# MoE item gathers: token numbers from one, and empty slots skipped by a bounds-checked indirect DMA inside the pair loop

A Trainium2 kernel in raw Bass, reviewed for correctness before it was run.

## The reference

~~~python
import jax, jax.numpy as jnp
from jax import lax
import numpy as np
D_MODEL = 1024
BATCH = 1
SEQ = 512
DEPTH = 1
HEAD_DIM = 64
SWA_Q_HEADS = 8
SWA_KV_HEADS = 2
SWA_WINDOW = 128
FOX_HEADS = 8
BLOCK = 128
ROPE_THETA = 10000.0
N_EXPERTS = 32
TOP_K = 4
D_FF_EXPERT = D_MODEL
SWIGLU_LIMIT = 7.0
SWIGLU_ALPHA = 1.702
EPS = 1e-6
NEG = -1e30
ATTN_SCALE = HEAD_DIM ** -0.5
SWA_Q_W = SWA_Q_HEADS * HEAD_DIM
SWA_KV_W = SWA_KV_HEADS * HEAD_DIM
FOX_W = FOX_HEADS * HEAD_DIM
IN_SPLITS = (SWA_Q_W, SWA_KV_W, SWA_KV_W, FOX_W, FOX_W, FOX_W, FOX_HEADS, 2 * D_MODEL)
IN_W = SWA_Q_W + 2 * SWA_KV_W + 3 * FOX_W + FOX_HEADS + 2 * D_MODEL
kernel_name = "hybrid_swa_sink_fox_moe_block"
def rms_norm(x, g):
    xf = x.astype(jnp.float32)
    y = xf * lax.rsqrt(jnp.mean(xf * xf, axis=-1, keepdims=True) + EPS)
    return (y * g.astype(jnp.float32)).astype(x.dtype)
def rope(x, positions):
    half = HEAD_DIM // 2
    inv = ROPE_THETA ** (-jnp.arange(half, dtype=jnp.float32) / half)
    ang = positions.astype(jnp.float32)[..., None] * inv
    cos = jnp.cos(ang)[:, :, None, :]
    sin = jnp.sin(ang)[:, :, None, :]
    xf = x.astype(jnp.float32)
    x1, x2 = xf[..., :half], xf[..., half:]
    return jnp.concatenate([x1 * cos - x2 * sin, x2 * cos + x1 * sin], axis=-1).astype(x.dtype)
def split_cols(p):
    idx, acc = [], 0
    for w in IN_SPLITS[:-1]:
        acc += w
        idx.append(acc)
    return jnp.split(p, idx, axis=-1)
def swa_sink_attention(q, k, v, sinks):
    B, S = q.shape[0], q.shape[1]
    nb = S // BLOCK
    G = SWA_Q_HEADS // SWA_KV_HEADS
    qb = q.reshape(B, nb, BLOCK, SWA_KV_HEADS, G, HEAD_DIM)
    kb = k.reshape(B, nb, BLOCK, SWA_KV_HEADS, HEAD_DIM)
    vb = v.reshape(B, nb, BLOCK, SWA_KV_HEADS, HEAD_DIM)
    def with_prev(t):
        prev = jnp.pad(t[:, :-1], ((0, 0), (1, 0), (0, 0), (0, 0), (0, 0)))
        return jnp.concatenate([prev, t], axis=2)
    kk, vv = with_prev(kb), with_prev(vb)
    s = jnp.einsum('bnqhgd,bnkhd->bnhgqk', qb, kk).astype(jnp.float32) * ATTN_SCALE
    qi = jnp.arange(BLOCK)[:, None]
    kj = jnp.arange(2 * BLOCK)[None, :]
    delta = qi + BLOCK - kj
    blk = jnp.arange(nb)[:, None, None]
    valid = (delta >= 0) & (delta < SWA_WINDOW) & (blk * BLOCK + kj - BLOCK >= 0)
    s = jnp.where(valid[None, :, None, None], s, NEG)
    sink = sinks.astype(jnp.float32).reshape(1, 1, SWA_KV_HEADS, G, 1, 1)
    m = jnp.maximum(jnp.max(s, axis=-1, keepdims=True), sink)
    p = jnp.exp(s - m)
    p = p / (jnp.sum(p, axis=-1, keepdims=True) + jnp.exp(sink - m))
    o = jnp.einsum('bnhgqk,bnkhd->bnqhgd', p.astype(v.dtype), vv)
    return o.reshape(B, S, SWA_Q_W)
def forgetting_attention(q, k, v, log_f):
    B, S = q.shape[0], q.shape[1]
    nb = S // BLOCK
    c = jnp.cumsum(log_f, axis=1).transpose(0, 2, 1)
    qb = q.reshape(B, nb, BLOCK, FOX_HEADS, HEAD_DIM).transpose(1, 0, 2, 3, 4)
    cq = c.reshape(B, FOX_HEADS, nb, BLOCK).transpose(2, 0, 1, 3)
    k_pos = jnp.arange(S)
    def block(args):
        q_blk, c_blk, n = args
        s = jnp.einsum('bqhd,bkhd->bhqk', q_blk, k).astype(jnp.float32) * ATTN_SCALE
        s = s + c_blk[..., None] - c[:, :, None, :]
        q_pos = n * BLOCK + jnp.arange(BLOCK)
        s = jnp.where((k_pos[None, :] <= q_pos[:, None])[None, None], s, NEG)
        p = jax.nn.softmax(s, axis=-1).astype(v.dtype)
        return jnp.einsum('bhqk,bkhd->bqhd', p, v)
    o = lax.map(block, (qb, cq, jnp.arange(nb)))
    return o.transpose(1, 0, 2, 3, 4).reshape(B, S, FOX_W)
def moe_ffn(h, w_router, b_router, w_gate_up, b_gate_up, w_down, b_down):
    B, S, D = h.shape
    N = B * S
    t = h.reshape(N, D)
    logits = (t @ w_router).astype(jnp.float32) + b_router.astype(jnp.float32)
    top_val, top_idx = lax.top_k(logits, TOP_K)
    gate = jax.nn.softmax(top_val, axis=-1)
    e_flat = top_idx.reshape(-1).astype(jnp.int32)
    tok_flat = jnp.repeat(jnp.arange(N, dtype=jnp.int32), TOP_K)
    w_flat = gate.reshape(-1)
    order = jnp.argsort(e_flat)
    e_sorted = e_flat[order]
    counts = jnp.zeros((N_EXPERTS,), jnp.int32).at[e_flat].add(1)
    padded = (counts + BLOCK - 1) // BLOCK * BLOCK
    pad_end = jnp.cumsum(padded)
    pad_start = pad_end - padded
    grp_start = jnp.cumsum(counts) - counts
    rank = jnp.arange(N * TOP_K, dtype=jnp.int32) - grp_start[e_sorted]
    dest = pad_start[e_sorted] + rank
    cap = N * TOP_K + N_EXPERTS * BLOCK
    n_blk = cap // BLOCK
    row_tok = jnp.full((cap,), N, jnp.int32).at[dest].set(tok_flat[order])
    row_w = jnp.zeros((cap,), jnp.float32).at[dest].set(w_flat[order])
    blk_expert = jnp.minimum(jnp.searchsorted(pad_end, jnp.arange(n_blk, dtype=jnp.int32) * BLOCK, side='right'),
                             N_EXPERTS - 1).astype(jnp.int32)
    t_pad = jnp.concatenate([t, jnp.zeros((1, D), t.dtype)], axis=0)
    xin = t_pad[row_tok].reshape(n_blk, BLOCK, D)
    def expert_block(args):
        xb, e = args
        gu = xb @ w_gate_up[e] + b_gate_up[e]
        g, u = gu[:, :D_FF_EXPERT], gu[:, D_FF_EXPERT:]
        g = jnp.minimum(g, SWIGLU_LIMIT)
        u = jnp.clip(u, -SWIGLU_LIMIT, SWIGLU_LIMIT)
        a = (u + 1.0) * (g * jax.nn.sigmoid(SWIGLU_ALPHA * g))
        return a @ w_down[e] + b_down[e]
    yb = lax.map(expert_block, (xin, blk_expert)).reshape(cap, D)
    y = jax.ops.segment_sum(yb * row_w[:, None].astype(yb.dtype), row_tok, num_segments=N + 1)[:N]
    return y.reshape(B, S, D)
def hybrid_layer(x, positions, norm1_g, w_in, b_forget, b_gate, q_norm_swa, k_norm_swa, sinks,
                 q_norm_fox, k_norm_fox, w_o_swa, w_o_fox, w_out, norm2_g, w_router, b_router,
                 w_gate_up, b_gate_up, w_down, b_down):
    B, S, D = x.shape
    h = rms_norm(x, norm1_g)
    proj = h @ w_in
    qa, ka, va, qf, kf, vf, fl, gl = split_cols(proj)
    qa = rope(rms_norm(qa.reshape(B, S, SWA_Q_HEADS, HEAD_DIM), q_norm_swa), positions)
    ka = rope(rms_norm(ka.reshape(B, S, SWA_KV_HEADS, HEAD_DIM), k_norm_swa), positions)
    va = va.reshape(B, S, SWA_KV_HEADS, HEAD_DIM)
    out_a = swa_sink_attention(qa, ka, va, sinks)
    qf = rms_norm(qf.reshape(B, S, FOX_HEADS, HEAD_DIM), q_norm_fox)
    kf = rms_norm(kf.reshape(B, S, FOX_HEADS, HEAD_DIM), k_norm_fox)
    vf = vf.reshape(B, S, FOX_HEADS, HEAD_DIM)
    log_f = jax.nn.log_sigmoid((fl + b_forget).astype(jnp.float32))
    out_b = forgetting_attention(qf, kf, vf, log_f)
    gates = jax.nn.sigmoid(gl + b_gate)
    g_a, g_b = gates[..., :D_MODEL], gates[..., D_MODEL:]
    merged = g_a * (out_a @ w_o_swa) + g_b * (out_b @ w_o_fox)
    x = x + merged @ w_out
    h2 = rms_norm(x, norm2_g)
    return x + moe_ffn(h2, w_router, b_router, w_gate_up, b_gate_up, w_down, b_down)
def setup_inputs(seed: int = 0) -> dict:
    key = jax.random.key(seed)
    ks = jax.random.split(key, 24)
    f32 = jnp.float32
    def nrm(k, shape, scale):
        return jax.random.normal(k, shape, f32) * scale
    L = DEPTH
    return {
        "x": nrm(ks[0], (BATCH, SEQ, D_MODEL), 1.0),
        "positions": (jnp.arange(SEQ, dtype=jnp.int32)[None, :]
                      + jax.random.randint(ks[1], (BATCH, 1), 0, 4096, dtype=jnp.int32)),
        "norm1_g": 1.0 + nrm(ks[2], (L, D_MODEL), 0.02),
        "w_in": nrm(ks[3], (L, D_MODEL, IN_W), D_MODEL ** -0.5),
        "b_forget": 3.0 + nrm(ks[4], (L, FOX_HEADS), 0.5),
        "b_gate": nrm(ks[5], (L, 2 * D_MODEL), 0.02),
        "q_norm_swa": 1.0 + nrm(ks[6], (L, HEAD_DIM), 0.02),
        "k_norm_swa": 1.0 + nrm(ks[7], (L, HEAD_DIM), 0.02),
        "sinks": nrm(ks[8], (L, SWA_Q_HEADS), 0.5),
        "q_norm_fox": 1.0 + nrm(ks[9], (L, HEAD_DIM), 0.02),
        "k_norm_fox": 1.0 + nrm(ks[10], (L, HEAD_DIM), 0.02),
        "w_o_swa": nrm(ks[11], (L, SWA_Q_W, D_MODEL), SWA_Q_W ** -0.5),
        "w_o_fox": nrm(ks[12], (L, FOX_W, D_MODEL), FOX_W ** -0.5),
        "w_out": nrm(ks[13], (L, D_MODEL, D_MODEL), D_MODEL ** -0.5),
        "norm2_g": 1.0 + nrm(ks[14], (L, D_MODEL), 0.02),
        "w_router": nrm(ks[15], (L, D_MODEL, N_EXPERTS), D_MODEL ** -0.5),
        "b_router": nrm(ks[16], (L, N_EXPERTS), 0.01),
        "w_gate_up": nrm(ks[17], (L, N_EXPERTS, D_MODEL, 2 * D_FF_EXPERT), D_MODEL ** -0.5),
        "b_gate_up": nrm(ks[18], (L, N_EXPERTS, 2 * D_FF_EXPERT), 0.01),
        "w_down": nrm(ks[19], (L, N_EXPERTS, D_FF_EXPERT, D_MODEL), D_FF_EXPERT ** -0.5),
        "b_down": nrm(ks[20], (L, N_EXPERTS, D_MODEL), 0.01),
    }
def reference(x, positions, norm1_g, w_in, b_forget, b_gate, q_norm_swa, k_norm_swa, sinks,
              q_norm_fox, k_norm_fox, w_o_swa, w_o_fox, w_out, norm2_g, w_router, b_router,
              w_gate_up, b_gate_up, w_down, b_down):
    for l in range(DEPTH):
        x = hybrid_layer(x, positions, norm1_g[l], w_in[l], b_forget[l], b_gate[l],
                         q_norm_swa[l], k_norm_swa[l], sinks[l], q_norm_fox[l], k_norm_fox[l],
                         w_o_swa[l], w_o_fox[l], w_out[l], norm2_g[l], w_router[l], b_router[l],
                         w_gate_up[l], b_gate_up[l], w_down[l], b_down[l])
    return x
_drawn_inputs = setup_inputs
def setup_inputs(seed=0):
    import zlib
    import numpy as np
    out = dict(_drawn_inputs(seed))
    spreads = {}
    factors = {'b_gate': 4.408,
     'q_norm_swa': 3.457,
     'k_norm_swa': 3.969,
     'sinks': 31.057,
     'k_norm_fox': 3.563,
     'b_gate_up': 8.0,
     'b_down': 8.0}
    for name, (base, spread) in spreads.items():
        noise = np.random.default_rng([zlib.crc32(name.encode()), seed]).standard_normal(out[name].shape)
        drawn = base * np.exp(spread * noise) if base else spread * noise
        out[name] = __import__('jax').numpy.asarray(drawn.astype(out[name].dtype))
    for name, factor in factors.items():
        out[name] = (out[name] * factor).astype(out[name].dtype)
    return out
~~~

## The kernel before

This version passed the check below.

Parts that the change does not touch are left out, as marked.

~~~python
from contextlib import ExitStack
import numpy as np
import concourse.bass as bass
from concourse import mybir
F32 = mybir.dt.float32
F32R = mybir.dt.float32r
BF16 = mybir.dt.bfloat16
I32 = mybir.dt.int32
ALU = mybir.AluOpType
ACT = mybir.ActivationFunctionType
AX = mybir.AxisListType
P = 128
HD = 64
ROPE_THETA = 10000.0
TOP_K = 4
LIMIT = 7.0
ALPHA = 1.702
EPS = 1e-6
NEG = -1e30
SCALE = HD ** -0.5
GW = 256
GROUP = 32
N_GROUPS = 3
SLOTS = GROUP * N_GROUPS
MAGIC = 12582912.0
TWO_PI = 2.0 * np.pi
C1 = 6.28125
C2 = float(np.float32(np.floor((TWO_PI - C1) * 2 ** 21) / 2 ** 21))
C3 = float(np.float32(TWO_PI - C1 - C2))
def bc(ap, axis, n):
    new = ap.unsqueeze(axis)
    shape = list(new.shape)
    shape[axis] = n
    return new.broadcast_to(shape)
def hybrid_block(nc, x, positions, norm1_g, w_in, b_forget, b_gate, q_norm_swa, k_norm_swa, sinks,
                 q_norm_fox, k_norm_fox, w_o_swa, w_o_fox, w_out, norm2_g, w_router, b_router,
                 w_gate_up, b_gate_up, w_down, b_down, out):
    T, D = x.shape[1:]
    NB, KD = T // P, D // P
    HF = b_forget.shape[1]
    HQ = sinks.shape[1]
    QW, FW = HQ * HD, HF * HD
    KV = (w_in.shape[2] - QW - 3 * FW - HF - 2 * D) // (2 * HD)
    KVW = KV * HD
    QKV = QW + 2 * KVW + 3 * FW
    E, F = w_gate_up.shape[1], w_down.shape[2]
    F2 = 2 * F
    assert (NB, KD, HQ, HF, KV, E, F, QKV) == (4, 8, 8, 8, 2, 32, 1024, 2304)
    KA, VA, QF = QW, QW + KVW, QW + 2 * KVW
    KF, VF = QF + FW, QF + 2 * FW
    FL, GATE = QKV, QKV + HF
    SWA_H, FOX_H = HQ + KV, 2 * HF
    N_QKV, N_GATE, N_O, N_OUT = QKV // GW, 2 * D // GW, D // GW, D // GW
    N_WIDE = N_QKV // 2
    QKV_OUT = N_WIDE + N_QKV % 2
    KH = KD // 2
    G_GATE, G_O = N_QKV, N_QKV + N_GATE
    G_OUT = G_O + N_O
    G_END = G_OUT + N_OUT
    SMALL, N_SMALL = 2 * GROUP, E // 2
    MAX_EXTRA = T * TOP_K // SMALL - 1
    LEVELS = -(-T // SMALL) - 1
    ITEMS = 2 * E + 2
    PAIRS = E // 2 - 1
    MAX_PAIRS = PAIRS + -(-MAX_EXTRA // 2)
# ... lines 66 to 70 left out
    with ExitStack() as ctx:
# ... lines 72 to 91 left out
        K = 1024
# ... lines 93 to 135 left out
        r2.rewind()
        xg = r2.put("xg", [SLOTS, D])
        xT = r2.put("xT", [P, KD, SLOTS])
        aT = r2.put("aT", [P, KD, SLOTS])
        y_at = r2.at
        y_hi = [r2.put(f"y_hi{n}", [P, D // 2], F32R) for n in range(3)]
# ... lines 142 to 162 left out
        HN = SWA_H + FOX_H
# ... lines 164 to 171 left out
        tok_i = const.put("tok_i", [P, NB], I32)
        tok_f = const.put("tok_f", [P, NB])
        minus_b = const.put("minus_b", [P, P], BF16)
        levels = const.put("levels", [P, LEVELS])
# ... lines 176 to 181 left out
        above = const.put("above", [P, 3])
        zeros = const.put("zeros", [P, E])
        place_rank = const.put("place_rank", [E, E])
        ekey_row = const.put("ekey_row", [E, E])
# ... lines 186 to 216 left out
        ssq_g = const.put("ssq_g", [P, N_OUT, NB])
        b_dn = [in_place_of("upto", "b_dn0", [P, D // 2]), in_place_of("c_rows", "b_dn1", [P, D // 2])]
        gateT = in_place_of("hs_sum", "gateT", [P, P])
        lg = in_place_of("mask_b", "lg", [P, NB, E])
        r_gt = in_place_of("iota_i", "r_gt", [P, NB, E])
        r_eq = in_place_of("g_sw", "r_eq", [P, NB, E])
        r_in = in_place_of("mx", "r_in", [P, NB, E])
        r_ex = in_place_of("den", "r_ex", [P, NB, E])
        put_even, put_even_b = in_place_of("upto", "put_even", [P, T], F32R), in_place_of("c_rows", "put_even_b", [P, T], F32R)
        put_odd = in_place_of("w_rt", "put_odd", [P, T], F32R)
        token_of = in_place_of("lgT", "token_of", [P, T])
        row_tab = r2.put("row_tab", [P, NB, E, 5], BF16)
        row_now = r2.put("row_now", [P, NB, 5], BF16)
        slot_tab = r2.put("slot_tab", [P, NB, E])
        experts = r2.put("experts", [1, ITEMS], I32)
        pairs = r2.put("pairs", [1, 1], I32)
        idx_g = r2.put("idx_g", [SLOTS, 1], I32)
        row_f = r2.put("row_f", [P, 2])
        put_row = r2.put("put_row", [P, 3])
        row_all = r2.put("row_all", [P, ITEMS, 2])
        slot_of = r2.put("slot_of", [P, 2, P])
        assert r2.at <= r2.start + 28 * K, r2.at - r2.start
        r2.at = y_at
        top8 = r2.put("top8", [P, NB, 8])
        need = r2.put("need", [P, NB])
        zsum = r2.put("zsum", [P, NB])
        sel_b = r2.put("sel_b", [P, NB, E], BF16)
        sign_b = r2.put("sign_b", [P, NB, E], BF16)
        slot_i = r2.put("slot_i", [P, 2, P], I32)
        token_i = r2.put("token_i", [P, T], I32)
        cnt = r2.put("cnt", [P, E])
        ext = r2.put("ext", [P, E])
        ext_in = r2.put("ext_in", [P, E])
        ext_ex = r2.put("ext_ex", [P, E])
        over = r2.put("over", [P, E, LEVELS])
        passed = r2.put("passed", [E, E])
        own = r2.put("own", [E, E])
# ... lines 254 to 266 left out
        pairs_f = r2.put("pairs_f", [1, 1])
        sel_f = r2.put("sel_f", [P, NB, SLOTS])
        assert r2.at <= y_end
        r2.rewind(28 * K)
# ... lines 271 to 273 left out
        dn_odd0 = r1.put("dn_odd0", [P, 4 * D])
        act_gu = r1.put("act_gu", [P, 2 * KD, SLOTS])
        act_g, act_u = act_gu[:, 0:KD, :], act_gu[:, KD:, :]
        act_s = r1.put("act_s", [P, KD, SLOTS])
        gate_all = r1.put("gate_all", [P, ITEMS, 2])
        xT_odd = r1.put("xT_odd", [P, KD, 2 * GROUP])
        ps = ctx.enter_context(nc.psum_tensor("ps", [P, 8, 512], F32))
        SUM_STEPS = (1, 3, 5, 6)
        SUM_BANKS = slice(6, 8)
        LAST_BANKS = (slice(0, 2), slice(2, 4), slice(6, 8), slice(4, 6))
        BIAS_BANKS = (4, 5, 6, 7)
        xT_a = ps[:, 6, 0:5 * SLOTS].rearrange("p (k s) -> p k s", k=5)
        xT_b = ps[:, 7, 0:3 * SLOTS].rearrange("p (k s) -> p k s", k=3)
        list_v = ps[:, 3, 0:10].rearrange("p (a n) -> p a n", a=2)
        cnt_col, order_row, big_ps = ps[0:E, 4, 64:65], ps[0:1, 0, 0:E], ps[:, 0, E:2 * E]
        extra_ps = ps[:, 3, 128:128 + 3 * E].rearrange("p (a x) -> p a x", a=3)
        h2_dram = nc.dram_tensor("h2_dram", (T, D), F32, kind="Internal").ap()
# ... lines 291 to 297 left out
        def sem(name):
            return ctx.enter_context(nc.semaphore(name))
# ... lines 300 to 331 left out
        lgT_ps, lgT_ready = sem("lgT_ps"), sem("lgT_ready")
        place_ps, gates_ready, gateT_ps, gateT_ready = (sem("place_ps"), sem("gates_ready"), sem("gateT_ps"),
                                                        sem("gateT_ready"))
        bdn_ps, bdn_out = sem("bdn_ps"), sem("bdn_out")
        items_ready, slots_ready = sem("items_ready"), sem("slots_ready")
        ranked, order_ps, order_ready = sem("ranked"), sem("order_ps"), sem("order_ready")
        cnt_ps, gates0_ps, rows0_ready = sem("cnt_ps"), sem("gates0_ps"), sem("rows0_ready")
        extra_ready, extra_ps_done, tables = sem("extra_ready"), sem("extra_ps_done"), sem("tables")
        row_sum, gates_step = sem("row_sum"), sem("gates_step")
        sel_ready, list_ps, idx_ready, xg_in = sem("sel_ready"), sem("list_ps"), sem("idx_ready"), sem("xg_in")
        xT_ps, xT_ready = sem("xT_ps"), sem("xT_ready")
        gu_used = [sem(f"gu_used{q}") for q in range(KD // 2)]
        bank_done, gu_out, gu_biased = sem("bank_done"), sem("gu_out"), sem("gu_biased")
        g_ready, u_ready, sig_ready, gs_ready = sem("g_ready"), sem("u_ready"), sem("sig_ready"), sem("gs_ready")
        a_ready = sem("a_ready")
        dn_used = [sem(f"dn_used{j}") for j in (0, 1)]
        y_high, y_kept, put_ready = sem("y_high"), sem("y_kept"), sem("put_ready")
        sums_ps, sums_added, out_done = sem("sums_ps"), sem("sums_added"), sem("out_done")
        row_copied, turn = sem("row_copied"), sem("turn")
        sel_wide = sem("sel_wide")
        x_raw, token_ready = sem("x_raw"), sem("token_ready")
        def groups(i):
            return N_GROUPS - i % 2
        def groups_before(i):
            return 3 * i - i // 2
        def lists_before(i):
            return 2 * i - i // 2
        def counted(per_pair, at, pair):
            return at if pair is None else pair * per_pair + at
        def gu_chunk(k):
            return gu_head[:, k, :] if k < 6 else gu_tail[:, k - 6, :]
        def dn_chunk(i, j):
            return (dn_odd0, dn_odd1)[j][:, :] if i % 2 else dn_even[:, j, :]
        def gu_columns(k, j):
            return gu_chunk(k).rearrange("p (b n) -> p b n", b=4)[:, :, j * P:(j + 1) * P]
        def rows_of(i):
            return xT_odd[:, :, :] if i % 2 else xT[:, :, 0:groups(i) * GROUP]
        def every_second(t):
            return slice(t // 2 * 2 * P + t % 2, (t // 2 + 1) * 2 * P, 2)
        def every_fourth(t):
            return slice(t // 4 * 4 * P + t % 4, (t // 4 + 1) * 4 * P, 4)
        units = [(c, b, h) for c in reversed(range(NB)) for b in (1, 0) for h in range(8)]
        NU = len(units)
        NP = NU // 2
        QKT = [(s, j) for s in range(4) for j in range((HQ // 2, KV, HF // 2, HF // 2)[s])]
        QKT_BANK = (4, 5, 2, 3)
# ... lines 378 to 385 left out
        BLOCKS = NU // 8
# ... lines 387 to 396 left out
        def scale_columns(u, s):
            n = 4 // scale_steps(u)
            return slice(s * n * P, (s + 1) * n * P), slice((4 - n) * P, 4 * P), 5 if u == BLOCKS - 1 else 4
        def high_after(p):
            for u in range(BLOCKS - 1):
# ... lines 402 to 404 left out
        def heads_of(u):
            c, fox, _ = units[8 * u]
            return slice(4 * fox, 4 * fox + 4), slice(c * P, (c + 1) * P)
        block = ctx.enter_context(nc.Block())
        @block.sync
        def _(sp):
# ... lines 411 to 446 left out
            def load_gu(e, q):
                src = w_gu_v[e, q] if isinstance(e, int) else w_gu_v[bass.ds(e, 1), q].rearrange("a p n -> (a p) n")
                two = gu_head[:, 2 * q:2 * q + 2, :] if q < 3 else gu_tail[:, :, :]
                sp.dma_start(two.rearrange("p a n -> p (a n)"), src).then_inc(gu_in[q], 16)
# ... lines 451 to 481 left out
            with sp.Fori(0, n_pairs) as pair:
                for i in (2, 3):
                    e = sp.value_load(experts[0:1, bass.ds(pair * 2 + i, 1)], min_val=0, max_val=E - 1)
                    for q in range(KD // 2):
                        gu_free(q, i, pair)
# ... lines 487 to 495 left out
        def _(pool):
# ... lines 497 to 503 left out
            then(g.affine_select(out=ident[:, :], in_=ident[:, :], compare_op=ALU.not_equal, fill=1.0,
                                 base=0, pattern=[[-1, P]], channel_multiplier=1))
            g.tensor_copy(ident_b[:, :], ident[:, :]).then_inc(ident_done, 1)
            g.memset(minus_half[:, :, :], -0.5)
            g.memset(wfl[:, :, HF:], 0.0)
            g.memset(lf[:, :, :], 0.0)
            g.memset(zeros[:, :], 0.0)
            for j in range(HD // 2):
                g.memset(inv[:, j:j + 1], float(np.float32(ROPE_THETA ** (-j / (HD // 2)))))
# ... lines 513 to 519 left out
            g.affine_select(out=upto[:, 0:P], in_=upto[:, 0:P], compare_op=ALU.is_ge, fill=0.0,
                            base=0, pattern=[[1, P]], channel_multiplier=-1)
            g.affine_select(out=before_b[:, :], in_=before_b[:, :], compare_op=ALU.is_gt, fill=0.0,
                            base=0, pattern=[[1, P]], channel_multiplier=-1)
            g.affine_select(out=mask_b[:, 0, :], in_=mask_b[:, 0, :], compare_op=ALU.is_gt, fill=NEG,
                            base=0, pattern=[[1, P]], channel_multiplier=-1)
            g.affine_select(out=mask_b[:, 1, :], in_=mask_b[:, 1, :], compare_op=ALU.is_ge, fill=NEG,
                            base=0, pattern=[[-1, P]], channel_multiplier=1)
            for row in range(0, P, 32):
                then(g.affine_select(out=c_pick[:, :], in_=c_pick[:, :], compare_op=ALU.not_equal, fill=1.0,
                                     base=-row, pattern=[[-1, HF]], channel_multiplier=1))
            g.tensor_copy(c_pick_r[:, :], c_pick[:, :])
            g.iota(iota_i[:, :], pattern=[[1, P]], base=0, channel_multiplier=0)
            then(g.iota(tok_i[:, :], pattern=[[P, NB]], base=0, channel_multiplier=1))
            g.tensor_copy(iota_f[:, :], iota_i[:, :])
            g.tensor_copy(tok_f[:, :], tok_i[:, :]).then_inc(consts, 1)
            for j in range(LEVELS):
                g.memset(levels[:, j:j + 1], float(SMALL * (j + 1)))
            g.memset(limits[:, 0:E:2], float(T - SLOTS))
            g.memset(limits[:, 1:E:2], float(T - SMALL))
            g.memset(first_place[:, :], 0.0)
# ... lines 541 to 545 left out
            ins.then_inc(tables, 1)
            pool.wait_ge(var_ready, 1)
            g.tensor_tensor(rstd[:, 0, :], ssq[:, 0, :], minus_half[:, 0, 0:NB], ALU.pow).then_inc(rstd_ready, 1)
            for c in range(NB):
                pool.wait_ge(hs_var, c + 1)
                g.tensor_tensor(hs_r[:, c, :], hs_sum[:, c, :], minus_half[:, c, :], ALU.pow).then_inc(hs_rstd, 1)
            for u in range(BLOCKS):
                pool.wait_ge(rden_done, u + 1)
                if u >= 2:
                    pool.wait_ge(rden_ps, steps_before(u - 1))
                g.tensor_copy(rden_wide[:, u % 2], bc(rden[:, 8 * u:8 * u + 8], 2, HD)).then_inc(den_ready, 1)
            pool.wait_ge(group_done, G_END)
            g.iota(slot_i[:, 0, :], pattern=[[0, 2], [1, 2 * GROUP]], base=0, channel_multiplier=0)
            then(g.iota(slot_i[:, 1, :], pattern=[[0, 4], [1, GROUP]], base=2 * GROUP, channel_multiplier=0))
            g.tensor_copy(slot_of[:, :, :], slot_i[:, :, :]).then_inc(slots_ready, 1)
            pool.wait_ge(var_ready, 2)
            g.tensor_tensor(rstd[:, 1, :], ssq[:, 1, :], minus_half[:, 0, 0:NB], ALU.pow).then_inc(rstd_ready, 1)
            pool.wait_ge(logits_ps, 1)
            then(g.iota(token_i[:, :], pattern=[[1, T]], base=0, channel_multiplier=0))
            then(g.tensor_copy(token_of[:, :], token_i[:, :]))
            def gather(i):
                n = 2 * GROUP if i % 2 else SLOTS
                g.indirect_dma_start(out=xg[0:n, :], out_offset=None, in_=h2_dram[:, :],
                                     in_offset=bass.IndirectOffsetOnAxis(ap=idx_g[0:n, 0:1], axis=0)).then_inc(xg_in, 16)
            def put(table, n):
                g.tensor_scalar(table[:, :], token_of[:, :], put_row[:, n:n + 1], None, ALU.is_equal).then_inc(put_ready, 1)
            pool.wait_ge(h2_stored, 16 * NB)
            pool.wait_ge(idx_ready, 2)
            gather(1)
            pool.wait_ge(idx_ready, 3)
            pool.wait_ge(x_raw, 2)
            gather(2)
            pool.wait_ge(items_ready, 1)
            n_pairs = pool.value_load(pairs[0:1, 0:1], min_val=PAIRS, max_val=MAX_PAIRS)
            pool.wait_ge(bdn_ps, 8)
            g.memset(y_hi[2][:, :].bitcast(F32), 0.0)
            then(g.memset(y_lo[2][:, :].bitcast(F32), 0.0))
            g.tensor_copy(put_odd[:, :], y_lo[2][:, :].bitcast(F32)).then_inc(put_ready, 1)
            then(g.tensor_copy(put_row[:, 1:3], row_all[:, 0, :]))
            put(put_even, 1)
            put(put_even_b, 2)
            with pool.Fori(0, n_pairs) as pair:
                pool.wait_ge(idx_ready, pair * 2 + 4)
                pool.wait_ge(x_raw, pair * 2 + 3)
                pool.sem_inc(turn, 1)
                gather(1)
                pool.wait_ge(sums_ps, pair * 4 + 4)
                g.tensor_copy(put_row[:, 0:1], row_all[:, bass.ds(pair * 2 + 1, 1), 0:1].rearrange("p a n -> p (a n)"))
                g.tensor_copy(put_row[:, 1:3], row_all[:, bass.ds(pair * 2 + 2, 1), :].rearrange("p a n -> p (a n)")).then_inc(row_copied, 1)
                pool.wait_ge(row_copied, pair + 1)
                pool.sem_inc(turn, 1)
                put(put_odd, 0)
                put(put_even, 1)
                put(put_even_b, 2)
                pool.wait_ge(idx_ready, pair * 2 + 5)
                pool.wait_ge(x_raw, pair * 2 + 4)
                pool.sem_inc(turn, 1)
                gather(2)
            pool.wait_ge(sums_ps, n_pairs * 4 + 4)
            g.tensor_copy(put_row[:, 0:1], row_all[:, bass.ds(n_pairs * 2 + 1, 1), 0:1].rearrange("p a n -> p (a n)")).then_inc(row_copied, 1)
            pool.wait_ge(row_copied, n_pairs + 1)
            pool.sem_inc(turn, 1)
            put(put_odd, 0)
        @block.scalar
        def _(act):
            sc = nc.scalar
            act.dma_start(vec_rows[0:8, :], norm1_g[0].rearrange("(r c) -> r c", c=P)).then_inc(rows_in, 16)
            act.dma_start(vec_rows[8:16, :], norm2_g[0].rearrange("(r c) -> r c", c=P)).then_inc(rows_in, 16)
            act.dma_start(vec_rows[16:32, :], b_gate[0].rearrange("(r c) -> r c", c=P)).then_inc(rows_in, 16)
            act.dma_start(bgu_rows[:, :], b_gate_up[0]).then_inc(rows_in, 16)
            for c in range(NB):
                act.wait_ge(x_in[c], 16)
                sc.activation(hn_tok[:, c, :], x_tok[:, c, :], ACT.Square,
                              accum_out=ssq[:, 0, c:c + 1]).then_inc(squared, 1)
            def split_high(g):
                act.wait_ge(stage_in[g % 2], stage_waits[g])
# ... lines 622 to 645 left out
            for g in range(G_GATE, G_O):
# ... lines 647 to 674 left out
                ins.then_inc(group_out, 1)
            sc.activation(snk[:, :], zeros[:, 0:HQ], ACT.Exp)
            for n in range(1, len(QKT), 2):
                s, j = QKT[n]
# ... lines 679 to 744 left out
            sc.copy(sel_f[:, :, 0:2 * GROUP], sel[:, :, 0, 0:2 * GROUP])
            sc.copy(sel_f[:, :, 2 * GROUP:], sel[:, :, 1, 0:GROUP]).then_inc(sel_wide, 1)
            act.wait_ge(gateT_ps, 1)
            sc.copy(gateT[:, :], ps[:, 5, 0:P]).then_inc(gateT_ready, 1)
# ... lines 749 to 773 left out
        def _(dve):
# ... lines 775 to 830 left out
            for part in (C1, C2, C3):
                then(v.scalar_tensor_tensor(out=ang[:, :, :], in0=ang_k[:, :, :], scalar=-part, in1=ang[:, :, :],
                                            op0=ALU.mult, op1=ALU.add))
            v.tensor_scalar(ang[:, :, :], ang[:, :, :], 3.1415925, -3.1415925, ALU.min, ALU.max).then_inc(ang_ready, 1)
            v.tensor_scalar(sink_neg[:, :], sink_bc[:, :], -1.0, None, ALU.mult)
            for g in range(2, G_GATE + 1):
# ... lines 837 to 843 left out
            v.scalar_tensor_tensor(out=fl_a[:, :, :], in0=fl[:, :, :], scalar=-1.0, in1=fl[:, :, :],
                                   op0=ALU.mult, op1=ALU.max).then_inc(fl_abs, 1)
            heads_a = [tok[:, c, 0:SWA_H * HD].rearrange("p (h d) -> p h d", d=HD) for c in range(NB)]
            heads_f = [tok[:, c, QF:QF + FOX_H * HD].rearrange("p (h d) -> p h d", d=HD) for c in range(NB)]
# ... lines 848 to 921 left out
            for p in range(NP + 1):
                if p < NP:
                    n = 2 * p
                    c, b, h = units[n]
                    two, bank, w = slice(n, n + 2), n % 4, width(n)
                    dve.wait_ge(scores, p + 1)
                    v.tensor_reduce(mx[:, two], ps[:, bank:bank + 2, 0:w], AX.X, ALU.max).then_inc(maxed, 1)
                    dve.wait_ge(maxed, p + 1)
                    if b == 0:
# ... lines 931 to 943 left out
                if p >= 4 and p % 4 == 0:
                    finish_sums(p // 4 - 1)
                if scale_step(p - 1) is not None:
                    scale_heads(*scale_step(p - 1))
                if high_after(p - 1) is not None:
                    keep_rest(high_after(p - 1))
            scale_heads(BLOCKS - 1, 0)
# ... lines 951 to 975 left out
            merge_low(KD - 1)
            def keep_even(k):
                dve.wait_ge(h2T_ps, k + 1)
                v.tensor_scalar(h2T[:, k, :], ps[:, 4, :], vcol[:, 8 + k:9 + k], None, ALU.mult).then_inc(h2T_out[0], 1)
            for m in range(N_OUT):
                if m + 1 < N_OUT:
                    split_low(G_OUT + m + 1)
                dve.wait_ge(group_done, G_OUT + m + 1)
                s, b0 = slice(m * GW, (m + 1) * GW), m % 2 * 2
                v.tensor_tensor(x_tok[:, :, s], x_tok[:, :, s],
                                ps[:, b0:b0 + 2, :].rearrange("p b (c n) -> p (b c) n", c=2), ALU.add).then_inc(x1_ready, 1)
                if m >= 1:
                    keep_even(2 * m - 2)
            keep_even(KD - 2)
            dve.wait_ge(x1_squared, N_OUT)
            v.tensor_reduce(ssq[:, 1, :], ssq_g[:, :, :].rearrange("p m c -> p c m"), AX.X, ALU.add).then_inc(x1_sum, 1)
            dve.wait_ge(x1_sum, 1)
            v.tensor_scalar(ssq[:, 1, :], ssq[:, 1, :], 1.0 / D, EPS, ALU.mult, ALU.add).then_inc(var_ready, 1)
            v.tensor_scalar(row_tab[:, :, :, 0], bc(zeros[:, :], 1, NB), tok_f[:, 0:1], None, ALU.add)
            for c in range(NB):
                v.memset(row_tab[:, c, :, 1], 1.0 * P * c)
            dve.wait_ge(lgT_ps, 1)
            v.tensor_copy(lgT[:, :], ps[:, 6, :]).then_inc(lgT_ready, 1)
            dve.wait_ge(rstd_ready, 2)
            dve.wait_ge(logits_ps, 1)
            for c in range(NB):
                ins = v.scalar_tensor_tensor(out=lg[:, c, :], in0=ps[:, 7, c * E:(c + 1) * E], scalar=rstd[:, 1, c:c + 1],
                                             in1=brt[:, :], op0=ALU.mult, op1=ALU.add)
            then(ins)
            for c in range(NB):
                ins = v.max(top8[:, c, :], lg[:, c, :])
            then(ins)
            least = bc(top8[:, :, TOP_K - 1], 2, E)
            v.tensor_tensor(r_ex[:, :, :], lg[:, :, :], bc(top8[:, :, 0], 2, E), ALU.subtract).then_inc(r_shifted, 1)
            v.tensor_tensor(r_eq[:, :, :], lg[:, :, :], least, ALU.is_equal)
            then(v.tensor_tensor(r_gt[:, :, :], lg[:, :, :], least, ALU.is_gt))
            v.tensor_reduce(need[:, :], r_gt[:, :, :], AX.X, ALU.add)
            for c in range(NB):
                ins = v.tensor_tensor_scan(r_in[:, c, :], r_eq[:, c, :], zeros[:, 0:E], 0.0, ALU.add, ALU.add)
            then(ins)
            then(v.tensor_scalar(need[:, :], need[:, :], -1.0, float(TOP_K), ALU.mult, ALU.add))
            then(v.tensor_tensor(r_in[:, :, :], r_in[:, :, :], bc(need[:, :], 2, E), ALU.is_le))
            then(v.tensor_tensor(r_eq[:, :, :], r_eq[:, :, :], r_in[:, :, :], ALU.mult))
            then(v.tensor_tensor(r_eq[:, :, :], r_eq[:, :, :], r_gt[:, :, :], ALU.add))
# ... lines 1020 to 1030 left out
            def item(i, pair):
                return slice(i, i + 1) if pair is None else bass.ds(pair * 2 + i, 1)
            def choose(i, e, pair=None):
                n = 1 if i % 2 else 2
# ... lines 1035 to 1038 left out
            def pick(i, e, pair=None):
                dve.wait_ge(list_ps, counted(2, i, pair))
                v.tensor_copy(row_now[:, :, :], row_tab[:, :, bass.ds(e, 1), :].rearrange("p c a t -> p c (a t)"))
                choose(i, bass.ds(e, 1), pair)
            def keep_gates(i, pair=None):
                n = 1 if i % 2 else 2
                own_gates = gate_all[:, item(i, pair), 0:n].rearrange("p a n -> p (a n)")
                then_gates(v.tensor_reduce(own_gates, list_v[:, 0:n, 2:5], AX.X, ALU.add), i, 1, pair)
                then_gates(v.scalar_tensor_tensor(out=own_gates, in0=place_of[:, 0:n], scalar=low_place[:, item(i, pair)],
                                                  in1=own_gates, op0=ALU.is_ge, op1=ALU.mult), i, 2, pair)
                v.scalar_tensor_tensor(out=own_gates, in0=place_of[:, 0:n], scalar=end_place[:, item(i, pair)],
                                       in1=own_gates, op0=ALU.is_lt, op1=ALU.mult)
            def then_gates(ins, i, step, pair):
                ins.then_inc(gates_step, 1)
                dve.wait_ge(gates_step, counted(4, 2 * i + step, pair))
            def index(i, pair=None):
                n = 1 if i % 2 else 2
                dve.wait_ge(list_ps, counted(2, i + 1, pair))
                if i > 1:
                    dve.wait_ge(xg_in, counted(32, 16 * i - 16, pair))
                v.tensor_reduce(row_f[:, 0:n], list_v[:, 0:n, 0:2], AX.X, ALU.add).then_inc(row_sum, 1)
                dve.wait_ge(row_sum, counted(2, i + 1, pair))
                v.tensor_copy(idx_g[0:2 * GROUP, :], row_f[0:2 * GROUP, 0:1])
                if i % 2 == 0:
                    v.tensor_copy(idx_g[2 * GROUP:SLOTS, :], row_f[2 * GROUP:SLOTS, 1:2])
                v.tensor_copy(row_all[:, item(i, pair), 0:n].rearrange("p a n -> p (a n)"), row_f[:, 0:n]).then_inc(idx_ready, 1)
            def move_first_rows():
                dve.wait_ge(x_raw, 1)
                v.tensor_tensor(xT[:, 0:5, :], xT_a, bc(g2_near[:, 0:5], 2, SLOTS), ALU.mult)
                v.tensor_tensor(xT[:, 5:KD, :], xT_b, bc(g2_near[:, 5:KD], 2, SLOTS), ALU.mult).then_inc(xT_ready, 1)
            def turn_rows(i, pair=None):
                turned_rows = rows_of(i)
                dve.wait_ge(xg_in, counted(32, 16 * i, pair))
                if i > 1:
                    dve.wait_ge(bank_done, counted(5, groups_before(i - 1), pair))
                near = xg[:, :].rearrange("s (k p a) -> s p k a", p=P, a=2)
                for n in range(groups(i)):
                    s = slice(n * GROUP, (n + 1) * GROUP)
                    for q in range(4):
                        r = slice(q * GROUP, (q + 1) * GROUP)
                        ins = v.transpose(turned_rows[r, :, s].rearrange("r (k a) s -> r k a s", a=2),
                                          near[s, r].rearrange("s p k a -> s k a p"))
                ins.then_inc(x_raw, 1)
                dve.wait_ge(x_raw, counted(2, i + 1, pair))
                v.tensor_tensor(turned_rows, turned_rows, bc(g2_near[:, :], 2, groups(i) * GROUP), ALU.mult).then_inc(xT_ready, 1)
            def turn_out(i, pair=None):
                if i > 0:
                    dve.wait_ge(a_ready, counted(2, i, pair))
                for n in range(groups(i)):
                    dve.wait_ge(bank_done, counted(5, groups_before(i) + n + 1, pair))
                    ins = v.transpose(act_gu[:, :, n * GROUP:(n + 1) * GROUP].rearrange("p (b k) s -> p b k s", k=4),
                                      ps[:, n, :].rearrange("p (b r k) -> p b k r", b=4, k=4))
                ins.then_inc(gu_out, 1)
            def activate(i, e, pair=None):
                at = bgu[:, e, :] if isinstance(e, int) else bgu[:, bass.ds(e, 1), :].rearrange("p a j -> p (a j)")
                rows = slice(0, groups(i) * GROUP)
                dve.wait_ge(gu_out, counted(2, i + 1, pair))
                v.tensor_tensor(act_gu[:, :, rows], act_gu[:, :, rows], bc(at, 2, groups(i) * GROUP), ALU.add).then_inc(gu_biased, 1)
                dve.wait_ge(gu_biased, counted(2, i + 1, pair))
                v.tensor_scalar(act_g[:, :, rows], act_g[:, :, rows], LIMIT, None, ALU.min).then_inc(g_ready, 1)
                v.tensor_scalar(act_u[:, :, rows], act_u[:, :, rows], LIMIT, -LIMIT, ALU.min, ALU.max).then_inc(u_ready, 1)
                dve.wait_ge(sig_ready, counted(2, i + 1, pair))
                v.tensor_tensor(act_g[:, :, rows], act_g[:, :, rows], act_s[:, :, rows], ALU.mult).then_inc(gs_ready, 1)
                dve.wait_ge(gs_ready, counted(2, i + 1, pair))
                dve.wait_ge(u_ready, counted(2, i + 1, pair))
                if i > 0:
                    dve.wait_ge(dn_used[1], counted(2, i, pair))
                v.scalar_tensor_tensor(out=aT[:, :, rows], in0=act_u[:, :, rows], scalar=1.0, in1=act_g[:, :, rows],
                                       op0=ALU.add, op1=ALU.mult).then_inc(a_ready, 1)
            def keep_low(i, pair=None):
                col = slice(i, i + 1) if pair is None else bass.ds(pair * 2 + i, 1)
                dve.wait_ge(y_high, counted(2, i + 1, pair))
                for a in (0,) if i % 2 else (0, 1):
# ... lines 1112 to 1125 left out
            dve.wait_ge(slots_ready, 1)
            choose(0, slice(0, 1))
            dve.wait_ge(cnt_ps, 1)
            v.tensor_copy(cnt[:, :], ps[:, 4, 0:E])
            v.scalar_tensor_tensor(out=key_row[:, :], in0=ps[0:E, 4, 0:E], scalar=float(E), in1=ekey_row[:, :],
                                   op0=ALU.mult, op1=ALU.add)
            then(v.scalar_tensor_tensor(out=key_col[:, :], in0=cnt_col, scalar=float(E), in1=ekey_col[:, :],
                                        op0=ALU.mult, op1=ALU.add))
            then(v.tensor_scalar(below[:, :], key_row[:, :], key_col[:, :], None, ALU.is_lt))
            then(v.tensor_reduce(rank[:, :], below[:, :], AX.X, ALU.add))
            v.tensor_scalar(at_place[:, :], place_rank[:, :], rank[:, :], None, ALU.is_equal)
            v.tensor_scalar(big_col[:, :], rank[:, :], N_SMALL - 0.5, None, ALU.is_ge).then_inc(ranked, 1)
            then(v.reciprocal(zsum[:, :], zsum[:, :]))
            v.tensor_tensor(r_gt[:, :, :], r_ex[:, :, :], bc(zsum[:, :], 2, E), ALU.mult).then_inc(gates_ready, 1)
            index(0)
            dve.wait_ge(gates_ready, 1)
            then(v.tensor_copy(row_tab[:, :, :, 2], r_gt[:, :, :]))
            then(v.tensor_tensor(r_ex[:, :, :], r_gt[:, :, :], row_tab[:, :, :, 2], ALU.subtract))
            then(v.tensor_copy(row_tab[:, :, :, 3], r_ex[:, :, :]))
            v.tensor_tensor(row_tab[:, :, :, 4], r_ex[:, :, :], row_tab[:, :, :, 3], ALU.subtract).then_inc(rows0_ready, 1)
            dve.wait_ge(order_ps, 1)
            v.tensor_copy(experts[:, 0:E], order_row).then_inc(order_ready, 1)
# ... lines 1148 to 1154 left out
            pick(1, e)
            then(v.scalar_tensor_tensor(out=cnt[:, :], in0=big_row[:, :], scalar=-1.0 * GROUP, in1=cnt[:, :],
                                        op0=ALU.mult, op1=ALU.add))
            then(v.tensor_tensor(over[:, :, :], bc(cnt[:, :], 2, LEVELS), bc(levels[:, :], 1, E), ALU.is_gt))
            then(v.tensor_reduce(ext[:, :], over[:, :, :], AX.X, ALU.add))
            then(v.tensor_tensor_scan(ext_in[:, :], ext[:, :], zeros[:, :], 0.0, ALU.add, ALU.add))
            then(v.tensor_tensor(ext_ex[:, :], ext_in[:, :], ext[:, :], ALU.subtract))
            then(v.tensor_scalar(ext_ex[:, :], ext_ex[:, :], float(SMALL), None, ALU.mult))
            v.scalar_tensor_tensor(out=ext_ex[:, :], in0=big_row[:, :], scalar=-1.0 * GROUP, in1=ext_ex[:, :],
                                   op0=ALU.mult, op1=ALU.add)
            number = tok_f[0:E, 0:1]
# ... lines 1166 to 1230 left out
        def _(pe):
# ... lines 1232 to 1254 left out
            def group_times_rows(dst, wh, wl, xh, xl):
# ... lines 1256 to 1260 left out
                return ins
            def token_group(bank, buffer, xh, xl, waits=False):
                for c in range(NB):
                    dst = ps[:, bank + c // 2, c % 2 * GW:(c % 2 + 1) * GW]
# ... lines 1265 to 1532 left out
            def bias_rows(h):
# ... lines 1534 to 1538 left out
                for c in range(NB):
                    pe.matmul(ps[:, BIAS_BANKS[c], :], gateT[c * E:(c + 1) * E, :], b_dn[h][c * E:(c + 1) * E, :],
                              start=True, stop=True).then_inc(bdn_ps, 1)
            def gate_up(i, pair=None, last=False):
                pe.wait_ge(xT_ready, counted(2, i + 1, pair))
                if i > 0:
# ... lines 1545 to 1634 left out
_INS = ["x", "positions", "norm1_g", "w_in", "b_forget", "b_gate", "q_norm_swa", "k_norm_swa", "sinks",
        "q_norm_fox", "k_norm_fox", "w_o_swa", "w_o_fox", "w_out", "norm2_g", "w_router", "b_router",
        "w_gate_up", "b_gate_up", "w_down", "b_down"]
def kernel(**inputs):
# ... lines 1639 to 1643 left out
    for name in _INS:
        a = _np.ascontiguousarray(inputs[name])
        arrays[f"in_{name}_dram"] = a
        args.append(nc.dram_tensor(f"in_{name}_dram", a.shape, mybir.dt.from_np(a.dtype), kind="ExternalInput").ap())
    args.append(nc.dram_tensor("out_0_dram", inputs["x"].shape, F32, kind="ExternalOutput").ap())
# ... lines 1649 to 1652 left out
~~~

## The change

Until now a slot of an expert item that held no token would have fetched row 0 of `h2_dram`. Token numbers in `row_tab` and `token_of` now start at one, so a row sum of zero marks an empty slot. Inside the pair loop an empty slot gets an index far above T - 1, and the gather's bounds check skips it. The gathers before the loop clamp the index to zero, so every row of `xg` has been written once before any row is left stale.

~~~diff
--- before.py
+++ after.py
@@ -231,8 +231,9 @@
         experts = r2.put("experts", [1, ITEMS], I32)
         pairs = r2.put("pairs", [1, 1], I32)
         idx_g = r2.put("idx_g", [SLOTS, 1], I32)
         row_f = r2.put("row_f", [P, 2])
+        free = r2.put("free", [P, 2])
         put_row = r2.put("put_row", [P, 3])
         row_all = r2.put("row_all", [P, ITEMS, 2])
         slot_of = r2.put("slot_of", [P, 2, P])
         assert r2.at <= r2.start + 28 * K, r2.at - r2.start
@@ -346,9 +347,9 @@
         a_ready = sem("a_ready")
         dn_used = [sem(f"dn_used{j}") for j in (0, 1)]
         y_high, y_kept, put_ready = sem("y_high"), sem("y_kept"), sem("put_ready")
         sums_ps, sums_added, out_done = sem("sums_ps"), sem("sums_added"), sem("out_done")
-        row_copied, turn = sem("row_copied"), sem("turn")
+        row_copied, turn, free_ready = sem("row_copied"), sem("turn"), sem("free_ready")
         sel_wide = sem("sel_wide")
         x_raw, token_ready = sem("x_raw"), sem("token_ready")
         def groups(i):
             return N_GROUPS - i % 2
@@ -560,14 +561,15 @@
             g.tensor_copy(slot_of[:, :, :], slot_i[:, :, :]).then_inc(slots_ready, 1)
             pool.wait_ge(var_ready, 2)
             g.tensor_tensor(rstd[:, 1, :], ssq[:, 1, :], minus_half[:, 0, 0:NB], ALU.pow).then_inc(rstd_ready, 1)
             pool.wait_ge(logits_ps, 1)
-            then(g.iota(token_i[:, :], pattern=[[1, T]], base=0, channel_multiplier=0))
+            then(g.iota(token_i[:, :], pattern=[[1, T]], base=1, channel_multiplier=0))
             then(g.tensor_copy(token_of[:, :], token_i[:, :]))
-            def gather(i):
+            def gather(i, used=None):
                 n = 2 * GROUP if i % 2 else SLOTS
                 g.indirect_dma_start(out=xg[0:n, :], out_offset=None, in_=h2_dram[:, :],
-                                     in_offset=bass.IndirectOffsetOnAxis(ap=idx_g[0:n, 0:1], axis=0)).then_inc(xg_in, 16)
+                                     in_offset=bass.IndirectOffsetOnAxis(ap=idx_g[0:n, 0:1], axis=0),
+                                     bounds_check=used, oob_is_err=False).then_inc(xg_in, 16)
             def put(table, n):
                 g.tensor_scalar(table[:, :], token_of[:, :], put_row[:, n:n + 1], None, ALU.is_equal).then_inc(put_ready, 1)
             pool.wait_ge(h2_stored, 16 * NB)
             pool.wait_ge(idx_ready, 2)
@@ -587,9 +589,9 @@
             with pool.Fori(0, n_pairs) as pair:
                 pool.wait_ge(idx_ready, pair * 2 + 4)
                 pool.wait_ge(x_raw, pair * 2 + 3)
                 pool.sem_inc(turn, 1)
-                gather(1)
+                gather(1, T - 1)
                 pool.wait_ge(sums_ps, pair * 4 + 4)
                 g.tensor_copy(put_row[:, 0:1], row_all[:, bass.ds(pair * 2 + 1, 1), 0:1].rearrange("p a n -> p (a n)"))
                 g.tensor_copy(put_row[:, 1:3], row_all[:, bass.ds(pair * 2 + 2, 1), :].rearrange("p a n -> p (a n)")).then_inc(row_copied, 1)
                 pool.wait_ge(row_copied, pair + 1)
@@ -599,9 +601,9 @@
                 put(put_even_b, 2)
                 pool.wait_ge(idx_ready, pair * 2 + 5)
                 pool.wait_ge(x_raw, pair * 2 + 4)
                 pool.sem_inc(turn, 1)
-                gather(2)
+                gather(2, T - 1)
             pool.wait_ge(sums_ps, n_pairs * 4 + 4)
             g.tensor_copy(put_row[:, 0:1], row_all[:, bass.ds(n_pairs * 2 + 1, 1), 0:1].rearrange("p a n -> p (a n)")).then_inc(row_copied, 1)
             pool.wait_ge(row_copied, n_pairs + 1)
             pool.sem_inc(turn, 1)
@@ -990,9 +992,9 @@
             dve.wait_ge(x1_squared, N_OUT)
             v.tensor_reduce(ssq[:, 1, :], ssq_g[:, :, :].rearrange("p m c -> p c m"), AX.X, ALU.add).then_inc(x1_sum, 1)
             dve.wait_ge(x1_sum, 1)
             v.tensor_scalar(ssq[:, 1, :], ssq[:, 1, :], 1.0 / D, EPS, ALU.mult, ALU.add).then_inc(var_ready, 1)
-            v.tensor_scalar(row_tab[:, :, :, 0], bc(zeros[:, :], 1, NB), tok_f[:, 0:1], None, ALU.add)
+            v.tensor_scalar(row_tab[:, :, :, 0], bc(zeros[:, :], 1, NB), tok_f[:, 0:1], 1.0, ALU.add, ALU.add)
             for c in range(NB):
                 v.memset(row_tab[:, c, :, 1], 1.0 * P * c)
             dve.wait_ge(lgT_ps, 1)
             v.tensor_copy(lgT[:, :], ps[:, 6, :]).then_inc(lgT_ready, 1)
@@ -1057,11 +1059,18 @@
                 if i > 1:
                     dve.wait_ge(xg_in, counted(32, 16 * i - 16, pair))
                 v.tensor_reduce(row_f[:, 0:n], list_v[:, 0:n, 0:2], AX.X, ALU.add).then_inc(row_sum, 1)
                 dve.wait_ge(row_sum, counted(2, i + 1, pair))
-                v.tensor_copy(idx_g[0:2 * GROUP, :], row_f[0:2 * GROUP, 0:1])
-                if i % 2 == 0:
-                    v.tensor_copy(idx_g[2 * GROUP:SLOTS, :], row_f[2 * GROUP:SLOTS, 1:2])
+                places = [(slice(0, 2 * GROUP), slice(0, 1))] + [(slice(2 * GROUP, SLOTS), slice(1, 2))] * (n - 1)
+                if pair is None:
+                    for rows, a in places:
+                        v.tensor_scalar(idx_g[rows, :], row_f[rows, a], -1.0, 0.0, ALU.add, ALU.max)
+                else:
+                    v.tensor_scalar(free[:, 0:n], row_f[:, 0:n], 0.5, 4.0 * T, ALU.is_lt, ALU.mult).then_inc(free_ready, 1)
+                    dve.wait_ge(free_ready, counted(2, i - 2, pair))
+                    for rows, a in places:
+                        v.scalar_tensor_tensor(out=idx_g[rows, :], in0=row_f[rows, a], scalar=-1.0, in1=free[rows, a],
+                                               op0=ALU.add, op1=ALU.add)
                 v.tensor_copy(row_all[:, item(i, pair), 0:n].rearrange("p a n -> p (a n)"), row_f[:, 0:n]).then_inc(idx_ready, 1)
             def move_first_rows():
                 dve.wait_ge(x_raw, 1)
                 v.tensor_tensor(xT[:, 0:5, :], xT_a, bc(g2_near[:, 0:5], 2, SLOTS), ALU.mult)
~~~

## The check

The check is the build for the chip, then a run in the instruction-level simulator with its race detector on. The run must end, and the outputs must be finite and agree with the reference within bounds. The ways it can end:

A. it passes
B. a data race: two accesses to the same memory (SBUF, PSUM or DRAM) that nothing orders, a PSUM bank conflict among them
C. a semaphore race: a wait that different increments can meet, or an increment or clear that is not ordered with a wait and can change what the wait sees
D. deadlock or hang: instructions wait on each other for ever, whether the build finds the cycle, the simulator stops, or the run times out
E. NaN or inf turns up in an output or on the way
F. wrong values: finite, but they differ from the reference by more than the check allows
G. a read of memory that was never written or still holds another tile's data, or an access out of bounds
H. the build refuses the kernel: no space, an operand or instruction that the hardware rules do not allow, or a check of the builder such as low-precision accumulation
I. the chip stops the program with an error

## The review, before the run

**Stale rows in `xg`.** This is the main new risk. With `bounds_check=T - 1, oob_is_err=False`, a skipped slot keeps what `xg` held before. Before the loop, `gather(1)` writes rows 0 to 63 and `gather(2)` writes rows 0 to 95, both with `used=None`. Their indices come from the `pair is None` branch, `-1.0, 0.0, ALU.add, ALU.max`, so an empty slot gives max(-1, 0) = 0. Every row that a loop trip reads therefore already holds a finite row of `h2_dram`. Item 0 does not read `xg`; `move_first_rows` takes it from PSUM.

**Effect of a stale row.** The gate columns of an empty slot sum to 0 in `keep_gates`. Activations are clamped by LIMIT, so y is finite and y times 0 is 0. The slot's `put_row` value is 0, and `token_of` now runs from 1 to 512, so its row of the put table is all zeros as well.

**Index arithmetic.**
- `row_tab[..., 0]` is p + 1, from 1 to 128, and column 1 is 128c. Both are exact in BF16, and a one-hot matmul sums them exactly.
- A real slot gives token + 1 - 1 + 0, from 0 to 511.
- An empty slot gives 0 - 1 + 2048 = 2047, above 511, so it is skipped.
- The conversion to I32 is of whole numbers.

**Consistency of the base.** `token_of` has `base=1`, and `row_all` copies `row_f` uncorrected, so the `is_equal` in `put` compares one-based with one-based. `tok_f` itself is unchanged, so `number = tok_f[0:E, 0:1]` is not disturbed. A hidden zero-based reader of `row_all` or `token_of` would break values; none is visible.

**`free_ready` counts.** Pool waits for `idx_ready` at `pair * 2 + 4` and `pair * 2 + 5`, and `index` produces value i + 1, so the loop calls are i = 3 and i = 4. `counted(2, i - 2, pair)` then waits for 2·pair + 1 and 2·pair + 2, with one increment per call. DVE is the only incrementer and the only waiter, and the increment precedes the wait, so there is no deadlock and no ambiguous wait.

**Ordering of `free`, `row_f` and `idx_g`.**
- `row_f` is read after the `row_sum` wait, and `free` after the `free_ready` wait.
- The next write of `free` follows the `xg_in` wait. That wait implies the previous gather, which itself waited for `idx_ready` from the previous `index` call.
- The same `xg_in` wait, `16 * i - 16`, protects `idx_g` from being overwritten while a gather uses it. For i = 3 and pair 0 it is 32, which is both early gathers.
- Publication of `idx_g` still rides on the later DVE copy that increments `idx_ready`, as in the passing version.

**Gather against transpose.** Pool still waits for `x_raw` at `pair * 2 + 3` and `pair * 2 + 4` before overwriting `xg`. Each gather increments `xg_in` once by 16, and the counts are unchanged. A gather with all slots empty would need a fully skipped DMA to complete its semaphore.

**Shapes and partitions.** `places` has one entry for odd items and two for even ones. Rows 64:96 use column 1 of `row_f` and `free`, matching `slot_of[:, 1, :]`. Both SBUF inputs of the `scalar_tensor_tensor` start at the same partition, 0 or 64, so the VectorE two-quadrant hazard in the Trainium skill (VectorE: DVE Perf Modes) does not arise.

**Space and builder.** `free` adds 32 bytes per partition (8 of data, padded) before the 28 KiB assertion. The visible puts, plus an assumed `y_lo` of 6144 bytes and `sel` of 2048, come to about 28,250 of 28,672 bytes before padding. One more semaphore looks affordable. Passing `oob_is_err=False` with `bounds_check=None` should be inert here, since the indices before the loop stay from 0 to 511.

**Least trusted place.** The bounds-checked `indirect_dma_start` deserves the least trust: whether skipped rows stay untouched, whether the semaphore still completes, and whether the builder accepts both argument forms.

Chances: A 83%, B 3%, C 1%, D 2%, E 2%, F 3%, G 2%, H 3%, I 1%.

Forecast: A

## The result

The version passed the check. It also gave the right result on a Trainium2 chip.

## An earlier try

An earlier version of this change deadlocked:

~~~text
DeadlockException: Deadlock detected!
simulate(): machine quiescent with 6 timeline(s) still parked — deadlock:
  core 0 I-1402: parked on SemWait { wait: SyncWait { sync_type: semaphore, id: 226, ant_name: Some("g_ready"), wait_mode: sem_ge_reg, wait_value: None, wait_reg: Some("Activation_tmp_1398") }, receive_overhead_ns: 4 }
  core 0 I-2551: parked on SemWait { wait: SyncWait { sync_type: semaphore, id: 241, ant_name: Some("free_ready"), wait_mode: sem_ge_reg, wait_value: None, wait_reg: Some("DVE_tmp_2460") }, receive_overhead_ns: 7 }
  core 0 I-6151: parked on SemWait { wait: SyncWait { sync_type: semaphore, id: 220, ant_name: Some("gu_used1"), wait_mode: sem_ge_reg, wait_value: None, wait_reg: Some("SP_tmp_429") }, receive_overhead_ns: 0 }
  core 0 I-6197: parked on DeviceAcquire { device: Engine { engine: DVE, component: WAIT_STAGE }, role: OTHER, parts: DeviceParts { mask: 65535, mode: 0 } }
  core 0 I-6229: parked on SemWait { wait: SyncWait { sync_type: semaphore, id: 234, ant_name: Some("y_kept"), wait_mode: sem_ge_reg, wait_value: None, wait_reg: Some("PE_tmp_5481") }, receive_overhead_ns: 12 }
[cut]
~~~

From that version to this one:

~~~diff
--- before.py
+++ after.py
@@ -1060,19 +1060,19 @@
                     dve.wait_ge(xg_in, counted(32, 16 * i - 16, pair))
                 v.tensor_reduce(row_f[:, 0:n], list_v[:, 0:n, 0:2], AX.X, ALU.add).then_inc(row_sum, 1)
                 dve.wait_ge(row_sum, counted(2, i + 1, pair))
                 places = [(slice(0, 2 * GROUP), slice(0, 1))] + [(slice(2 * GROUP, SLOTS), slice(1, 2))] * (n - 1)
                 if pair is None:
                     for rows, a in places:
                         v.tensor_scalar(idx_g[rows, :], row_f[rows, a], -1.0, 0.0, ALU.add, ALU.max)
                 else:
                     v.tensor_scalar(free[:, 0:n], row_f[:, 0:n], 0.5, 4.0 * T, ALU.is_lt, ALU.mult).then_inc(free_ready, 1)
-                    dve.wait_ge(free_ready, counted(2, i, pair))
+                    dve.wait_ge(free_ready, counted(2, i - 2, pair))
                     for rows, a in places:
                         v.scalar_tensor_tensor(out=idx_g[rows, :], in0=row_f[rows, a], scalar=-1.0, in1=free[rows, a],
                                                op0=ALU.add, op1=ALU.add)
                 v.tensor_copy(row_all[:, item(i, pair), 0:n].rearrange("p a n -> p (a n)"), row_f[:, 0:n]).then_inc(idx_ready, 1)
             def move_first_rows():
                 dve.wait_ge(x_raw, 1)
                 v.tensor_tensor(xT[:, 0:5, :], xT_a, bc(g2_near[:, 0:5], 2, SLOTS), ALU.mult)
                 v.tensor_tensor(xT[:, 5:KD, :], xT_b, bc(g2_near[:, 5:KD], 2, SLOTS), ALU.mult).then_inc(xT_ready, 1)
             def turn_rows(i, pair=None):
~~~

## Which parts matter

Each of these was run through the same check:

- the change without its part at lines 994 to 1063 (from `v.tensor_scalar(row_tab[:, :, :, 0], bc(zeros[:, :], 1, NB), tok_f[:, `) of the kernel before: gave wrong values ("output 0 (1, 512, 1024): relative error 5.506e-01 (under 2e-2 is asked for); farthest at (0, 398, 75): 1.0624126195907593 for -2.6190340518951416")

## Why

**The `free_ready` wait.** This was the fragile line, and the earlier try shows it. `index` runs in the loop with i = 3 and i = 4. Pool's waits for `idx_ready` at `pair * 2 + 4` and `pair * 2 + 5` fix that, since `index(0)` to `index(2)` raise it to 3. `free_ready` is raised only in the `else` branch, so nothing has raised it before the loop. The first call raises it to 1 and `counted(2, i - 2, pair)` asks for 1; the second raises it to 2 and asks for 2. Each later trip adds 2 to both sides.

The earlier try asked for `counted(2, i, pair)`. In DVE's order the i = 3 call of pair 0 first issues the increment to 1 and then waits for 3. The second and third increments belong to the i = 4 call and to the next trip, both behind that wait. DVE is waiter and sole incrementer, so it waits for itself. The tool shows a DVE wait parked on `free_ready`, with others parked on `g_ready`, `gu_used1` and `y_kept`. Between the two versions only this line differs, and the later one passes. The sibling waits use `i + 1` because their semaphores also count the calls made before the loop.

**The wait itself.** `free` is written and then read on the same engine. The Trainium skill (VectorE: DVE Perf Modes) says that program order alone does not make such a read safe. Leaving the wait out: not run.

**One-based numbers.** `row_tab` gets `tok_f[:, 0:1], 1.0, ALU.add, ALU.add`, `token_of` gets `base=1`, and `row_all` keeps the one-based `row_f`. `put` thus compares like with like, and only `idx_g` subtracts 1.

The run without lines 994 to 1063 drops both the `row_tab` offset and the new index code but keeps `base=1`. Gathers then fetch the right rows, but the value t meets `token_of` at column t - 1 and token 0 meets none. That explains the relative error of 5.506e-01.

**Skipped rows.** In the loop an empty slot gives 0 - 1 + 2048 = 2047, above the bound of 511. Its row of `xg` keeps old data, which must be finite, because a zero weight applied by multiplication does not remove a NaN: NaN times 0 is NaN. The lines that apply the gate to y are not shown. Before the loop the clamp `-1.0, 0.0, ALU.add, ALU.max` gives index 0, and `gather(1)` and `gather(2)` pass no bound. They fill rows 0 to 63 and 0 to 95. If a slot was empty, skipping it in those two as well could have left a row that neither gather had filled; not run.

**Reuse.** `dve.wait_ge(xg_in, counted(32, 16 * i - 16, pair))` holds the next write of `idx_g` until earlier gathers have finished; for i = 3, pair 0 it is 32, both early gathers. The `x_raw` waits still protect `xg`. The `idx_ready` increment still sits on the DVE copy after the index writes.

**Not settled.** Nothing shown counts how many slots were skipped, or whether any gather was skipped whole. If the loop runs its minimum of 15 pairs, `gather(2, T - 1)` in the last trip serves item 14·2 + 4 = 32, beyond the 32 items 0 to 31; its contents are not visible. No timing is shown.

## On a chip

The simulator pass left open whether a real indirect DMA leaves skipped rows of `xg` untouched and still raises `xg_in` by the full 16; the Trainium skill (DMA: Bandwidth & Descriptors) says only the full count means that the data has landed, and its rules do not cover bounds-checked skips. The reported right result on a Trainium2 chip shows that the waits the run depended on were met and that any skips these inputs caused did no harm; it does not show that skipped rows were untouched, since other finite data there would also meet a zero gate. A gather whose rows are all skipped is not shown to have occurred.

## The review in hindsight

The forecast was right. The deciding step was working out from Pool's waits that "the loop calls are i = 3 and i = 4", so that `counted(2, i - 2, pair)` asks for "2·pair + 1 and 2·pair + 2, with one increment per call". The same count applied to the earlier try's `counted(2, i, pair)` gives 3 against one increment, which is the deadlock shown.

The consistency check of `row_tab`, `row_all` and `token_of` was also borne out: the run that kept `base=1` without the `row_tab` offset gave wrong values. The stale-row argument looked at the right lines, the unbounded early gathers and the clamp.

Two points were looser than they read. "Activations are clamped by LIMIT, so y is finite" is not quite the code: `act_g` is limited only from above by `LIMIT, None, ALU.min`. What keeps y finite for a stale row is that the row is a finite row of `h2_dram`; the zero gate and the empty put row then cancel it. The space figure of about 28,250 bytes leaned on assumed sizes; the build accepted the layout.

## What to carry to other kernels

When a new semaphore is raised only inside a loop, count its first increment from zero. An offset copied from sibling waits that also count calls before the loop can make an engine wait for an increment that stands behind its own wait. When numbering changes base, follow every table and comparison that carries the number, and change them together. When a transfer may skip rows, find the line that first fills every row with finite data.
